# A change to a kernel

A Trainium2 kernel in raw Bass. Each change is traced through the code before it is run; then its result is given, and at the end why.

## The inputs

From the reference program:

~~~python
D_MODEL = 1024
BATCH = 1
SEQ = 256
DEPTH = 1
MIX_WIDTH = D_MODEL
POOL_WIDTH = MIX_WIDTH // 2
POOL_WINDOWS = (2, 4, 8, 16)
N_POOL_GROUPS = len(POOL_WINDOWS)
POOL_GROUP_WIDTH = POOL_WIDTH // N_POOL_GROUPS
ATTN_WIDTH = MIX_WIDTH - POOL_WIDTH
HEAD_DIM = 64
N_HEADS = ATTN_WIDTH // HEAD_DIM
IN_WIDTH = POOL_WIDTH + 3 * ATTN_WIDTH + N_HEADS
D_FF = 4 * D_MODEL
BLOCK_Q = 128
LN_EPS = 1e-5
NEG_INF = -1e30
ALPHA = float((2.0 * DEPTH) ** 0.25)
BETA = float((8.0 * DEPTH) ** -0.25)
DEPTH_2 = 2
N_MIXERS = 4
EPS = 1e-6
D_FF_2 = 2816
REL_BUCKETS = 32
REL_MAX_DIST = 2048
REL_HEADS = 8
A_HEADS = 8
A_HEAD_DIM = D_MODEL // A_HEADS
IDX_HEADS = 8
IDX_DIM = 64
TOPK_MAX = 256
Q_BLOCK = 128
A_SPLITS = (D_MODEL, 2 * D_MODEL, 3 * D_MODEL,
            3 * D_MODEL + IDX_HEADS * IDX_DIM,
            3 * D_MODEL + IDX_HEADS * IDX_DIM + IDX_DIM)
A_IN = 3 * D_MODEL + IDX_HEADS * IDX_DIM + IDX_DIM + IDX_HEADS
B_CHUNK = 128
B_HALF = 3 * D_MODEL
B_GROUPS = 8
def setup_inputs(seed=0):
    out = dict(first_inputs(seed))
    for name, value in second_inputs(seed + 1).items():
        if name != "x":
            out[name + "_2"] = value
    return out
def setup_inputs(seed=0):
    import zlib
    import numpy as np
    out = dict(_drawn_inputs(seed))
    spreads = {}
    factors = {'b_b_in_2': 3.995, 'b_ln_g_2': 3.398, 'b_ln_b_2': 8.0, 'b_b_sp_2': 3.303}
    for name, (base, spread) in spreads.items():
        noise = np.random.default_rng([zlib.crc32(name.encode()), seed]).standard_normal(out[name].shape)
        drawn = base * np.exp(spread * noise) if base else spread * noise
        out[name] = __import__('jax').numpy.asarray(drawn.astype(out[name].dtype))
    for name, factor in factors.items():
        out[name] = (out[name] * factor).astype(out[name].dtype)
    return out
~~~

## The kernel

This version passes the check below. Parts that the changes do not touch are left out, as marked.

~~~python
from collections import namedtuple
from contextlib import ExitStack
import numpy as np
import concourse.bass as bass
from concourse import mybir
F32 = mybir.dt.float32
F32R = mybir.dt.float32r
ACT = mybir.ActivationFunctionType
ALU = mybir.AluOpType
AX_X = mybir.AxisListType.X
P = 128
SEQ = 256
TT = SEQ // P
D = 1024
KD = D // P
N = 512
# ... lines 17 to 19 left out
VW = 1024
VRING = 2
WIDTH = 512
HEADS = 8
# ... lines 24 to 30 left out
LN_EPS, EPS = 1e-5, 1e-6
MASKED, TAKEN = -1e30, -3e38
BUCKETS, MAX_DIST = 32, 2048
# ... lines 34 to 63 left out
Fused = namedtuple("Fused", "chunks tiles rows s lead start up down gated")
Unit = namedtuple("Unit", "kind m i last to factor wait")
def fused_shape(first, end, chunks, tiles):
    rows = tiles // 2
    s = 2 + rows
    return Fused(
        chunks=chunks, tiles=tiles, rows=rows, s=s, lead=RING - s,
        start=first + 2 + RING - s,
        up=[first] + [first + 2 + s * c for c in range(chunks)],
        down=[first + 4 + s * c for c in range(chunks - 1)] + [end - rows],
        gated=tiles == 2)
def build(nc, dr):
    with ExitStack() as ctx:
# ... lines 77 to 80 left out
        def sem(name):
            return ctx.enter_context(nc.semaphore(name))
        def stage(name, signals, first=0, count=0):
            return namedtuple(name, "first end " + signals)(
                first, first + count, *[sem(f"{name}_{s}") for s in signals.split()])
# ... lines 86 to 89 left out
        h = sb("h", [P, TT, D])
        xt = sb("xt", [P, 2, KD, SEQ], F32R)
        hid = sb("hid", [P, 2 * N])
        ht = sb("ht", [P, 2, 2, 4, SEQ], F32R)
        hlf = also("hlf", [P, 2, 1024], 4096)
# ... lines 95 to 97 left out
        reg = sb("reg", [P, 7168])
# ... lines 99 to 101 left out
        st = sb("st", [P, 264])
        acc = ctx.enter_context(nc.psum_tensor("acc", [P, 4, N], F32))
        mm = ctx.enter_context(nc.psum_tensor("mm", [P, 2, N], F32))
        tp = ctx.enter_context(nc.psum_tensor("tp", [P, 2, N], F32))
        SQ, RSTD, VAR, MV, BN, WI, PSC, BF, LRSTD = 0, 2, 4, 6, 10, 82, 106, 110, 166
        GAIN, BU = 192, 240
        CQ, MX, NEG, RS, REC, HALF, TOP = 112, 128, 132, 168, 148, 152, 156
        U1, V1, QT1, KT1, CF, NCF, GZ, GE = 0, 1024, 2048, 3072, 4096, 4352, 4608, 4864
        JUNK = 5120
        POOLW, BUCK, TABLE, REL, ONES = 5120, 5632, 6016, 6400, 6656
        QT2, KT2, V2, KI, SCORE, SEL = 0, 2048, 4096, 6144, 6400, 6656
        VB, WSP = 0, 6144
        raw_loaded = [sem(f"raw_loaded{i}") for i in range(RAW)]
        vec_loaded = [sem(f"vec_loaded{i}") for i in range(VRING)]
        hi_done, lo_done, slab_used = sem("hi_done"), sem("lo_done"), sem("slab_used")
        const_loaded, half_set, idr_ready = sem("const_loaded"), sem("half_set"), sem("idr_ready")
        small_loaded, bands_loaded, h_loaded = sem("small_loaded"), sem("bands_loaded"), sem("h_loaded")
        x_loaded, x_hi, x_lo = [sem("x_loaded0"), sem("x_loaded1")], sem("x_hi"), sem("x_lo")
        table_ready, table_copied = sem("table_ready"), sem("table_copied")
# ... lines 121 to 137 stand in the diff
            gain = GAIN + 8 * (i - 1) if 1 <= i <= 6 else None
            return Norm(order, 4 * i, TT * max(i - 1, 0), max(i - 1, 0), gain, split_to, *norm_sems)
        at = [0]
        def slabs(n):
            at[0] += n
            return dict(first=at[0] - n, count=n)
        w_in = stage("w_in", PROJ, **slabs(9))
        gates = stage("gates", "z_ready abs_ready exp_ready ln_ready cf_ready nc_hi nc_ready cq_ready")
        pool = stage("pool", "d_ready d_copied y_ready y_scaled hi_ready xt_ready")
        att1 = stage("att1", ATT)
        w_out = stage("w_out", "acc_ready", **slabs(4))
        l0 = stage("l0", LAYER)
        mlp = stage("mlp", "unit_ready crossed evac hid_ready hi_ready ht_ready acc_ready", **slabs(4 * (DFF1 // 512)))
        l1 = stage("l1", LAYER)
# ... lines 152 to 155 left out
        a_out = stage("a_out", "acc_ready", **slabs(4))
# ... lines 157 to 159 left out
        vln = stage("vln", LAYER + " done")
        mixb = stage("mixb", FUSED + " mix_ready", **slabs(4 * (HALF_B // 512)))
        ffd = stage("ffd", FUSED, **slabs(3 * (DFF2 // 256)))
# ... lines 163 to 165 left out
        f_ffa, f_ffb, f_ffc, f_ffd = (fused_shape(s.first, s.end, DFF2 // 256, 2) for s in (ffa, ffb, ffc, ffd))
        n0, n1, n2, n3, n4, n5, n6, n7 = (norm_stage(i, order, end) for i, (order, end) in enumerate((
# ... lines 168 to 170 left out
        def unit_list(stg, parts):
            out, m, ready = [], stg.first, 0
            for kind, dest, step, factor in parts:
                for i in range(1 if kind == "wide" else 2):
                    last = kind == "wide" or i == 1
                    ready += not last
                    out.append(Unit(
                        kind=kind, m=m, i=i, last=last, to=None if dest is None else dest + i * step,
                        factor=factor,
                        wait=(slab_used, m + (1 if kind == "wide" else 2)) if last
# ... lines 181 to 186 left out
        A_UNITS = unit_list(a_in, [("tokens", V2, D, None), ("wide", 0, 0, None), ("turned", None, 0, None),
                                   ("turned", QT2, N, None), ("turned", QT2 + D, N, None),
                                   ("turned", KT2, N, None), ("turned", KT2 + D, N, None),
                                   ("tokens", V2 + N, D, None)])
# ... lines 191 to 196 left out
        GROUPS = [(t, hh) for t in range(TT) for hh in range(2)]
        ptf, att = hlf[:, 0, :], hlf[:, 1, :]
        nc_hi, nc_lo = ht[0:HEADS, 0, 1, 2, :], ht[0:HEADS, 0, 1, 3, :]
        def scores_of(g):
            pair = acc[:, 2 * (g % 2):2 * (g % 2) + 2, :].rearrange("p b (i n) -> p (b i) n", i=2)
            return pair[:, :, 0:P * (GROUPS[g][0] + 1)]
        def half_of(head):
            return 64 * (head % 4 // 2), (2 * (head // 4) + head % 2) * SEQ
        def by_head(ap):
            return ap.rearrange("p (i n) -> p i n", i=4)
        def place_of(g):
            return N * g if GROUPS[g][0] == 0 else 0
# ... lines 209 to 215 stand in the diff
            else:
                eng.wait_ge(src.acc_ready, ready)
        def unit_done(eng, stg, f, c, i):
            if i == 0:
                eng.wait_ge(stg.unit_ready, c + 1)
            else:
                eng.wait_ge(slab_used, f.up[c] + 2)
        def split_by(stg, f, c, i):
# ... lines 224 to 228 left out
        def unit_buf(c, i):
            return hid[:, i * N:(i + 1) * N]
# ... lines 231 to 238 left out
        def _(sp):
            def load(m):
                if m >= RAW:
                    sp.wait_ge(lo_done, m - RAW + 1)
                sp.dma_start(raw[:, m % RAW, :], dr["slabs"][m]).then_inc(raw_loaded[m % RAW], 16)
            for m in range(RAW):
                if m < 2:
                    sp.dma_start(hlf[:, m, :], dr["x_turned"][:, m, :]).then_inc(x_loaded[m], 16)
                load(m)
            for m in range(RAW, SLABS):
# ... lines 249 to 255 stand in the diff
        @block.gpsimd
        def _(pq):
            def load_vec(v, free, count):
                if free is not None:
                    pq.wait_ge(free, count)
                src = dr["vectors"][v]
# ... lines 262 to 272 stand in the diff
                for t in range(TT):
                    power(n, SQ + t, EPS, t, n.sq_ready, n.tiles, RSTD)
            pq.dma_start(idf[:, :], dr["identity"]).then_inc(const_loaded, 16)
            pq.dma_start(causal[:, :], dr["causal"]).then_inc(const_loaded, 16)
            for place, name in ((reg[0:BUCKETS, BUCK:BUCK + DISTS], "buckets"),
                                (reg[0:BUCKETS, REL:REL + HEADS], "rel_table"),
                                (reg[:, POOLW:POOLW + 4 * P], "pool_w"),
                                (st[:, PSC:PSC + 4], "pool_scale"),
                                (st[0:HEADS, BF:BF + 1], "b_f"),
                                (st[:, GAIN:GAIN + 48], "gains"),
                                (st[:, BU:BU + 24], "bias_u")):
                pq.dma_start(place, dr[name]).then_inc(small_loaded, 16)
            nc.gpsimd.memset(st[:, HALF:HALF + 1], -0.5).then_inc(half_set, 1)
            pq.wait_ge(gates.z_ready, 1)
            pq.dma_start(h[:, :, :].rearrange("p t d -> p (t d)")[:, 0:12 * P], dr["bands"])\
# ... lines 288 to 290 left out
            pq.wait_ge(table_copied, 1)
            pq.dma_start(dr["table"], reg[0:HEADS, TABLE:TABLE + DISTS]).then_inc(table_stored, 16)
            pq.wait_ge(pool.d_ready, 2)
            for t in range(TT):
                pq.dma_start(h[:, t, :], dr["x"][t * P:(t + 1) * P, :]).then_inc(h_loaded, 16)
            pq.wait_ge(half_set, 1)
            for t in range(TT):
                power(l0, MV + 2 * t + 1, LN_EPS, t, l0.var_ready)
            load_vec(2, n0.sum_ready, n0.groups + 4)
            load_vec(3, n0.sum_ready, n0.groups + 4)
            pq.wait_ge(table_stored, 16)
            table, tables = dr["table"], dr["tables"]
            pq.dma_start(tables, bass.AP(tensor=table.tensor, offset=table.offset,
                                         ap=[[0, P], [1, HEADS * DISTS]])).then_inc(tables_stored, 16)
            b_sp = dr["b_sp"]
            pq.dma_start(bspb[:, :, :].rearrange("p g n -> p (g n)"),
                         bass.AP(tensor=b_sp.tensor, offset=b_sp.offset, ap=[[0, P], [1, 8 * P]]))\
              .then_inc(bsp_loaded, 16)
            for t in range(TT):
                power(l1, MV + 2 * t + 1, LN_EPS, t, l1.var_ready)
                power(n1, SQ + t, EPS, t, n1.sq_ready, n1.tiles, RSTD)
            load_vec(4, n1.sum_ready, n1.groups + 4)
            load_vec(5, n1.sum_ready, n1.groups + 4)
            rms(n2)
            pq.wait_ge(n2.sum_ready, n2.groups + 4)
            pq.wait_ge(tables_stored, 16)
            pq.dma_start(htf[:, :].rearrange("p (i n) -> p i n", i=HEADS),
# ... lines 318 to 320 left out
            rms(n3)
            pq.wait_ge(n3.sum_ready, n3.groups + 4)
            pq.dma_start(reg[:, WSP:WSP + 8 * P], dr["w_sp"]).then_inc(wsp_loaded, 16)
            pq.wait_ge(wsp_loaded, 16)
            w_sp = reg[:, WSP:WSP + 8 * P].rearrange("p (g n) -> p g n", g=8)
            nc.gpsimd.affine_select(out=w_sp, in_=w_sp, compare_op=ALU.is_ge, fill=0.0, base=0,
                                    pattern=[[0, 8], [1, P]], channel_multiplier=-1).then_inc(wsp_masked, 1)
            rms(n4)
            rms(n5)
            load_vec(6, b_in.evac, 4)
            pq.wait_ge(n5.sum_ready, n5.groups + 4)
            rows = dr["vectors"][FIRST_GATE]
            pq.dma_start(htf[:, :], bass.AP(tensor=rows.tensor, offset=rows.offset, ap=[[0, P], [1, 2 * VW]]))\
              .then_inc(gate_loaded, 16)
            load_vec(7, b_in.evac, 8)
            load_vec(8, b_in.evac, 12)
            for t in range(TT):
                power(vln, MV + 2 * t + 1, EPS, t, vln.var_ready)
            load_vec(9, vln.done, 8)
# ... lines 340 to 346 stand in the diff
                act.wait_ge(raw_loaded[m % RAW], 16 * (m // RAW + 1))
                if m >= RING:
                    act.wait_ge(slab_used, m - RING + 1)
                nc.scalar.activation(whi[:, m % RING, :], raw[:, m % RAW, :], ACT.Copy).then_inc(hi_done, 1)
            splits = Splits(hi, SLABS)
            def tp_to_xt(ready, g, k, t, done):
                act.wait_ge(ready, g + 1)
                nc.scalar.activation(xt[:, 0, k:k + 4, t * P:(t + 1) * P], by_head(tp[:, g % 2, :]),
                                     ACT.Copy).then_inc(done, 1)
            def xt_hi(n, g):
                j, t = n.order[g]
                act.wait_ge(n.tp_ready, n.groups + g + 1)
                to, src = xt[:, 0, 4 * j:4 * j + 4, t * P:(t + 1) * P], by_head(acc[:, 2 * t + j, :])
                if n.gain is None:
                    ins = nc.scalar.activation(to, src, ACT.Copy)
                else:
                    for k in range(4):
                        at = n.gain + 4 * j + k
                        ins = nc.scalar.activation(to[:, k, :], src[:, k, :], ACT.Copy, scale=st[:, at:at + 1])
                ins.then_inc(n.hi_ready, 1)
            def square(n, t):
                act.wait_ge(n.sum_ready, n.groups + max(g for g in range(4) if n.order[g][1] == t) + 1)
                if t > 0:
                    act.wait_ge(n.sq_ready, n.tiles + t)
                nc.scalar.activation(reg[:, JUNK:JUNK + D], h[:, t, :], ACT.Square,
                                     scale=D ** -0.5, accum_out=st[:, SQ + t:SQ + t + 1])\
                  .then_inc(n.sq_ready, 1)
            def norm(n, squares=True):
                for g in range(4):
                    xt_hi(n, g)
                    if g == 1 and n.order is BY_TILE:
                        if squares:
                            square(n, 0)
                        splits.upto(min(splits.next + 1, n.split_to))
                    if g == 3 and n.order is BY_HALF:
                        splits.upto(min(splits.next + 1, n.split_to))
                        square(n, 0)
                    if g == 3 and squares:
                        square(n, 1)
            def rb_copy(n):
                act.wait_ge(n.row_ready, n.rows + 1)
                nc.scalar.activation(rb[:, :], acc[:, 0, 0:SEQ], ACT.Copy).then_inc(n.rb_ready, 1)
            def fused(stg, f, n, gate):
                def crossed(c, i):
# ... lines 391 to 394 left out
                    nc.scalar.activation(halves_of(unit_buf(c, i)), pair[:, :, SEQ:N], ACT.Copy)\
                      .then_inc(stg.crossed, 1)
                def hidden_hi(c, i):
                    act.wait_ge(stg.hid_ready, 2 * c + i + 1)
                    if f.gated:
                        to, src = ht[:, c % 2, 0, i, :], unit_buf(c, i)[:, 0:SEQ]
                    else:
                        to = ht[:, c % 2, 0, 2 * i:2 * i + 2, :].rearrange("p q n -> p (q n)")
                        src = unit_buf(c, i)
                    nc.scalar.activation(to, src, ACT.Copy).then_inc(stg.hi_ready, 1)
# ... lines 405 to 440 left out
            def attention(a, tiles, base, end, between):
                def exps(g):
                    act.wait_ge(a.bias_ready, g + 1)
                    if g >= 2:
                        act.wait_ge(a.tp_ready, key_blocks(g))
                    keys = P * (GROUPS[g][0] + 1)
                    s = scores_of(g)
                    for i in range(4):
                        n, r = NEG + 4 * (g % 2) + i, RS + 4 * g + i
                        ins = nc.scalar.activation(
                            hid[:, place_of(g) + i * keys:place_of(g) + (i + 1) * keys],
                            s[:, i, :], ACT.Exp, bias=st[:, n:n + 1],
                            accum_out=st[:, r:r + 1])
                    ins.then_inc(a.p_ready, 1)
                def turned(g):
                    if g >= 2:
                        act.wait_ge(a.pv_ready, g)
                    for kb in range(GROUPS[g][0] + 1):
                        n = key_blocks(g) + kb
                        act.wait_ge(a.tp_ready, n + 1)
                        nc.scalar.activation(ptf[:, place_of(g) + kb * N:place_of(g) + (kb + 1) * N],
                                             tp[:, n % 2, :], ACT.Copy).then_inc(a.pt_ready, 1)
# ... lines 463 to 480 left out
            for j in range(2):
                act.wait_ge(x_loaded[j], 16)
                nc.scalar.activation(xt[:, 0, 4 * j:4 * j + 4, :].rearrange("p k n -> p (k n)"),
                                     hlf[:, j, :], ACT.Copy).then_inc(x_hi, 1)
# ... lines 485 to 487 left out
            nc.scalar.activation(idr[:, :], idf[:, :], ACT.Copy).then_inc(idr_ready, 1)
            for n, u in enumerate(IN_UNITS):
                if n == GATE_UNIT + 2:
# ... lines 491 to 494 left out
                    nc.scalar.activation(e, e, ACT.Exp, scale=-1.0).then_inc(gates.exp_ready, 1)
                    act.wait_ge(gates.exp_ready, 1)
                    nc.scalar.activation(e, e, ACT.Ln, bias=1.0).then_inc(gates.ln_ready, 1)
                if n == GATE_UNIT + 4:
                    act.wait_ge(gates.cf_ready, 1)
                    nc.scalar.activation(nc_hi, reg[0:HEADS, NCF:NCF + SEQ], ACT.Copy).then_inc(gates.nc_hi, 1)
                splits.upto(u.m + RING)
            def pooled():
                splits.upto(w_in.end + RING)
                act.wait_ge(pool.y_scaled, 4)
                nc.scalar.activation(xt[:, 0, 0:4, :].rearrange("p k n -> p (k n)"), htf[:, 1024:2048],
                                     ACT.Copy).then_inc(pool.hi_ready, 1)
# ... lines 507 to 512 left out
            def relus(g):
# ... lines 514 to 517 left out
                nc.scalar.activation(by_head(hlf[:, g % 2, 0:keys]), scores_of(g), ACT.Relu, scale=DI ** -0.5)\
# ... lines 519 to 525 left out
            attention(att2, D // P, 0, a_in.end, lambda: None)
# ... lines 527 to 529 left out
            fused(ffc, f_ffc, n4, silu_gate(ffc))
            norm(n5)
            for n, u in enumerate(B_UNITS):
                splits.upto(u.m + RING)
                if n == 1:
                    rb_copy(n5)
                v = reg[:, u.to:u.to + N]
                act.wait_ge(b_in.evac, n + 1)
                nc.scalar.activation(v, v, ACT.Gelu_apprx_tanh).then_inc(b_in.gelu_ready, 1)
# ... lines 539 to 546 stand in the diff
            def step(ins):
                steps[0] += 1
                ins.then_inc(vector_step, 1)
                dve.wait_ge(vector_step, steps[0])
            def lo(m):
                dve.wait_ge(hi_done, m + 1)
                nc.vector.tensor_tensor(wlo[:, m % RING, :], raw[:, m % RAW, :], whi[:, m % RING, :],
                                        ALU.subtract).then_inc(lo_done, 1)
            splits = Splits(lo, SLABS)
            def half(t, j):
                return h[:, t, j * N:(j + 1) * N]
            def vec_of(v, width=VW, start=0):
                return vec[:, v % VRING, start:start + width]
            def vec_wait(v):
                dve.wait_ge(vec_loaded[v % VRING], 16 * (v // VRING + 1))
            def tp_to_xt(ready, g, k, t, done):
                dve.wait_ge(ready, g + 1)
                nc.vector.tensor_tensor(xt[:, 1, k:k + 4, t * P:(t + 1) * P], by_head(tp[:, g % 2, :]),
                                        xt[:, 0, k:k + 4, t * P:(t + 1) * P], ALU.subtract).then_inc(done, 1)
            def layer(l, n, src, t, v):
                acc_done(dve, src, 2 if src is w_out else 1, t == 1)
                for j in range(2):
                    step(nc.vector.scalar_tensor_tensor(half(t, j), half(t, j), ALPHA, acc[:, 2 * t + j, :],
                                                        ALU.mult, ALU.add))
                for j in range(2):
                    step(nc.vector.bn_stats(st[:, BN + 6 * j:BN + 6 * j + 6], half(t, j)))
                nc.vector.bn_aggr(st[:, MV + 2 * t:MV + 2 * t + 2],
                                  st[:, BN:BN + 12].rearrange("p (c s) -> p c s", s=6)).then_inc(l.var_ready, 1)
                dve.wait_ge(l.var_ready, t + 1)
                vec_wait(v)
                vec_wait(v + 1)
                for j in range(2):
                    step(nc.vector.scalar_tensor_tensor(half(t, j), half(t, j), st[:, MV + 2 * t:MV + 2 * t + 1],
                                                        vec_of(v, N, j * N), ALU.subtract, ALU.mult))
                dve.wait_ge(l.rstd_ready, t + 1)
                for j in range(2):
                    ins = nc.vector.scalar_tensor_tensor(
                        half(t, j), half(t, j), st[:, LRSTD + t:LRSTD + t + 1], vec_of(v + 1, N, j * N),
                        ALU.mult, ALU.add)
                    ins.then_inc(n.sum_ready, 1)
            def rms(n, t, v):
                vec_wait(v)
                dve.wait_ge(n.sum_ready, n.groups + 2 * t + 2)
                dve.wait_ge(n.rstd_ready, n.tiles + t + 1)
                for j in range(2):
                    nc.vector.scalar_tensor_tensor(xn_tile(t)[:, j * N:(j + 1) * N], half(t, j),
                                                   st[:, RSTD + t:RSTD + t + 1], vec_of(v, N, j * N),
                                                   ALU.mult, ALU.mult).then_inc(xn_ready, 1)
            def add_acc(n, src, g, factor, ready, last):
                j, t = n.order[g]
                acc_done(dve, src, ready, last)
                nc.vector.scalar_tensor_tensor(half(t, j), acc[:, 2 * t + j, :], factor, half(t, j),
                                               ALU.mult, ALU.add).then_inc(n.sum_ready, 1)
            def xt_lo(n, g):
                j, t = n.order[g]
                dve.wait_ge(n.hi_ready, n.groups + g + 1)
                place = slice(4 * j, 4 * j + 4), slice(t * P, (t + 1) * P)
                to, hi = xt[:, 1, place[0], place[1]], xt[:, 0, place[0], place[1]]
                src = by_head(acc[:, 2 * t + j, :])
                if n.gain is None:
                    ins = nc.vector.tensor_tensor(to, src, hi, ALU.subtract)
                else:
                    for k in range(4):
                        at = n.gain + 4 * j + k
                        ins = nc.vector.scalar_tensor_tensor(to[:, k, :], src[:, k, :], st[:, at:at + 1],
                                                             hi[:, k, :], ALU.mult, ALU.subtract)
                ins.then_inc(n.xt_ready, 1)
            def norm(n, src, factor):
                add_acc(n, src, 0, factor, 1, False)
                add_acc(n, src, 1, factor, 2, False)
# ... lines 617 to 622 left out
            def fused(stg, f, n, unit):
                def taken(c, i):
                    dve.wait_ge(stg.crossed, 2 * c + i + 1)
                    pair = pair_of(stg, i)
                    nc.vector.tensor_tensor(halves_of(unit_buf(c, i)), pair[:, :, 0:SEQ],
                                            halves_of(unit_buf(c, i)), ALU.add).then_inc(stg.evac, 1)
                    dve.wait_ge(stg.evac, 2 * c + i + 1)
                def scaled(c, i):
                    for b in range(2):
                        x = unit_buf(c, i)[:, b * SEQ:(b + 1) * SEQ]
                        nc.vector.tensor_tensor(x, x, rb[:, :], ALU.mult).then_inc(stg.scaled, 1)
                def hidden_lo(c, i):
                    dve.wait_ge(stg.hi_ready, 2 * c + i + 1)
                    if f.gated:
                        x = unit_buf(c, i)[:, 0:SEQ]
                        hi, to = ht[:, c % 2, 0, i, :], ht[:, c % 2, 1, i, :]
                    else:
                        x = unit_buf(c, i)
                        hi, to = (ht[:, c % 2, part, 2 * i:2 * i + 2, :].rearrange("p q n -> p (q n)")
                                  for part in range(2))
                    nc.vector.tensor_tensor(to, x, hi, ALU.subtract).then_inc(stg.ht_ready, 1)
                splits.upto(f.start - f.gated)
                for c in range(f.chunks):
# ... lines 646 to 662 left out
                    for i in range(2):
# ... lines 664 to 667 left out
                        last = f.gated and (c, i) == (f.chunks - 1, 1)
# ... lines 669 to 691 left out
            def squared_unit(c, i):
                x = unit_buf(c, i)
                nc.vector.scalar_tensor_tensor(x, x, 0.0, x, ALU.max, ALU.mult).then_inc(mlp.hid_ready, 1)
            def mixed_unit(c, i):
# ... lines 696 to 705 left out
                nc.vector.tensor_tensor(x, mixed_of(c, i), x, ALU.mult).then_inc(mixb.hid_ready, 1)
            def normalize_v(c, t):
# ... lines 708 to 716 left out
                dve.wait_ge(vln.rstd_ready, t + 1)
# ... lines 718 to 720 left out
                nc.vector.scalar_tensor_tensor(x, x, st[:, LRSTD + t:LRSTD + t + 1], shift, ALU.mult, ALU.add)\
                  .then_inc(vln.done, 1)
            def attention(a, width, tiles, base, end, post, between, filler):
                def maxima(g):
# ... lines 725 to 736 left out
                    else:
                        nc.vector.tensor_scalar(neg, mx, -1.0, None, ALU.mult).then_inc(a.bias_ready, 1)
                def scaled(g):
# ... lines 740 to 742 left out
                    if g == 2:
                        dve.wait_ge(a.xtp_ready, tiles // 4)
# ... lines 745 to 772 left out
            def evacuate(stg, n, u):
                dve.wait_ge(*u.wait)
                if u.kind == "wide" and stg is w_in:
                    nc.vector.tensor_scalar(reg[0:HEADS, GZ:GZ + SEQ], mm[0:HEADS, n % 2, 0:SEQ],
                                            st[0:HEADS, BF:BF + 1], None, ALU.add).then_inc(gates.z_ready, 1)
# ... lines 778 to 788 left out
                to = hid[:, u.i * N:(u.i + 1) * N] if queries else reg[:, u.to:u.to + N]
                if stg is a_in and u.kind == "tokens":
                    if n < 2:
                        dve.wait_ge(n2.rstd_ready, n2.tiles + u.i + 1)
# ... lines 793 to 844 left out
            def pooled():
# ... lines 846 to 857 left out
                dve.wait_ge(pool.hi_ready, 1)
                nc.vector.tensor_tensor(xt[:, 1, 0:4, :].rearrange("p k n -> p (k n)"), htf[:, D:2 * D],
                                        xt[:, 0, 0:4, :].rearrange("p k n -> p (k n)"), ALU.subtract)\
                  .then_inc(pool.xt_ready, 1)
            attention(att1, DH1, WIDTH // P, WIDTH // P, w_in.end, mask_diagonal, pooled,
                      lambda: None)
            dve.wait_ge(h_loaded, 16 * TT)
# ... lines 865 to 875 left out
            def index(g):
# ... lines 877 to 880 left out
                for i in range(4):
                    rel = hlf[:, g % 2, i * keys:(i + 1) * keys]
                    w = WI + 8 * t + 4 * hh + i
                    if hh == 0 and i == 0:
                        step(nc.vector.tensor_scalar(score, rel, st[:, w:w + 1], 0.0, ALU.mult, ALU.add))
                    elif i < 3:
                        step(nc.vector.scalar_tensor_tensor(score, rel, st[:, w:w + 1], score,
                                                            ALU.mult, ALU.add))
                    else:
                        nc.vector.scalar_tensor_tensor(score, rel, st[:, w:w + 1], score, ALU.mult, ALU.add)\
                          .then_inc(idx.rel_used, 1)
                        dve.wait_ge(idx.rel_used, g + 1)
            def select(t, part):
                keys = P * (t + 1)
                score, sel = reg[:, SCORE:SCORE + keys], reg[:, SEL + t * SEQ:SEL + t * SEQ + keys]
                if part == 0:
                    diagonal = reg[:, SCORE + keys - P:SCORE + keys]
                    step(nc.vector.tensor_tensor(diagonal, diagonal, causal[:, :], ALU.add))
                for r in range(TOPK // 16):
                    step(nc.vector.max(out=st[:, TOP:TOP + 8], in_=score))
                    step(nc.vector.match_replace(out=score, in_to_replace=st[:, TOP:TOP + 8],
# ... lines 902 to 904 left out
                step(nc.vector.tensor_scalar(sel, score, TAKEN / 2, MASKED, ALU.is_gt, ALU.mult))
                diagonal = reg[:, SEL + t * SEQ + keys - P:SEL + t * SEQ + keys]
                step(nc.vector.tensor_tensor(diagonal, diagonal, causal[:, :], ALU.add))
# ... lines 908 to 915 left out
            def bias_and_select(g, s):
# ... lines 917 to 919 left out
                step(nc.vector.scalar_tensor_tensor(s, s, DH2 ** -0.5, bias, ALU.mult, ALU.add))
                sel = reg[:, SEL + t * SEQ:SEL + t * SEQ + keys]
                step(nc.vector.tensor_tensor(s, s, spread(sel, [[0, 4], [1, keys]]), ALU.add))
            attention(att2, DH2, D // P, 0, a_in.end, bias_and_select,
# ... lines 924 to 930 left out
            def stats(n):
# ... lines 932 to 934 left out
                return nc.vector.bn_stats(st[:, at:at + 6], reg[:, u.to:u.to + N])
            for n, u in enumerate(B_UNITS):
                vec_wait(4 + n // 4)
                dve.wait_ge(*u.wait)
                if n < 2:
                    dve.wait_ge(n5.rstd_ready, n5.tiles + n + 1)
                nc.vector.scalar_tensor_tensor(reg[:, u.to:u.to + N], mm[:, n % 2, :],
                                               st[:, RSTD + u.i:RSTD + u.i + 1],
                                               vec_of(4 + n // 4, N, (n // 2 % 2) * N), ALU.mult, ALU.add)\
# ... lines 944 to 946 left out
                    stats(n - 1)
            step(stats(len(B_UNITS) - 1))
            for t in range(TT):
                nc.vector.bn_aggr(st[:, MV + 2 * t:MV + 2 * t + 2],
                                  st[:, BN + 36 * t:BN + 36 * t + 36].rearrange("p (c s) -> p c s", s=6))\
                  .then_inc(vln.var_ready, 1)
            normalize_v(0, 0)
            normalize_v(0, 1)
# ... lines 955 to 964 stand in the diff
                nc.tensor.matmul(out, a[0], b[0], start=first, stop=False)
                nc.tensor.matmul(out, a[0], b[1], start=False, stop=False)
                return nc.tensor.matmul(out, a[1], b[0], start=False, stop=last)
            def x_tile(k, t):
                return [xt[:, i, k, t * P:(t + 1) * P] for i in range(2)]
            def x_all(k):
                return [xt[:, i, k, :] for i in range(2)]
            def col(m, k, start=0, n=N):
                return [w[:, m % RING, k * N + start:k * N + start + n] for w in (whi, wlo)]
            def row(m, k, half):
                return [w[:, m % RING, k * D + half * N:k * D + (half + 1) * N] for w in (whi, wlo)]
            def wide(m, k, start, n):
                return [w[:, m % RING, k * SEQ + start:k * SEQ + start + n] for w in (whi, wlo)]
            def token_part(bank, m, t, ks, ready=None, release=False):
                for k in ks:
# ... lines 980 to 982 left out
                    if release and k % 4 == 3:
                        ins.then_inc(slab_used, 1)
                if ready is not None:
                    ins.then_inc(ready, 1)
            def token_unit(bank, m, t, last, ready):
                token_part(bank, m, t, range(KD), None if last else ready, last)
            def project(stg, n, u):
                if n >= 2:
                    if stg is not w_in or n - 2 < GATE_UNIT:
                        pe.wait_ge(stg.evac, n - 1)
                    elif n - 2 == GATE_UNIT:
# ... lines 994 to 996 left out
                if u.kind == "tokens":
                    token_unit(n % 2, u.m, u.i, u.last, stg.unit_ready)
                elif u.kind == "turned":
                    for j in range(2):
                        for k in range(KD):
# ... lines 1002 to 1006 left out
                            if u.last and j == 1 and k % 4 == 3:
                                ins.then_inc(slab_used, 1)
                    if not u.last:
                        ins.then_inc(stg.unit_ready, 1)
                else:
# ... lines 1012 to 1014 left out
                    ins.then_inc(slab_used, 1)
            def out_part(stg, t, j, half):
# ... lines 1017 to 1019 left out
                for k in range(2):
                    ins = product(acc[:, 2 * t + half, :], x_tile(2 * j + k, t), row(m, k, half),
                                  j == 0 and k == 0, j == n - 1 and k == 1)
                return ins
            def out_slab(stg, t, j):
# ... lines 1025 to 1028 left out
                for k in range(2):
                    for half in range(2):
                        ins = product(acc[:, 2 * t + half, :], x_tile(2 * j + k, t), row(m, k, half),
                                      j == 0 and k == 0, j == n - 1 and k == 1)
                        if t == 0 and j == n - 1 and k == 1:
                            ins.then_inc(stg.acc_ready, 1)
                if t == 1:
                    ins.then_inc(slab_used, 1)
            def turn_group(n, g):
                j, t = n.order[g]
                pe.wait_ge(n.sum_ready, n.groups + g + 1)
# ... lines 1040 to 1042 left out
                ins.then_inc(n.tp_ready, 1)
            def x_ready(n, j, t):
                pe.wait_ge(n.xt_ready, n.groups + n.order.index((j, t)) + 1)
            def turn_rstd(n):
                pe.wait_ge(n.rstd_ready, n.tiles + TT)
# ... lines 1048 to 1062 left out
            def fused(stg, f, norm, following=None):
                last = f.chunks - 1
# ... lines 1065 to 1095 left out
                def up(c, i):
# ... lines 1097 to 1101 left out
                    for b in range(2):
                        for part in range(2):
                            ins = across(bank(i, b), f.up[c], at_of(i, b), range(4 * part, 4 * part + 4))
                            if i == 1 and b == 1:
                                ins.then_inc(slab_used, 1)
                    if i == 0:
                        ins.then_inc(stg.unit_ready, 1)
                def up_by_half():
# ... lines 1110 to 1115 left out
                    across(bank(1, 1), f.up[0], at_of(1, 1), range(4)).then_inc(slab_used, 1)
# ... lines 1117 to 1121 left out
                    across(bank(1, 1), f.up[0], at_of(1, 1), range(4, KD)).then_inc(slab_used, 1)
                def up_by_tile():
                    for t in range(TT):
# ... lines 1125 to 1134 left out
                    ins.then_inc(slab_used, 2)
                def down(c, q, t, half):
                    m = f.down[c] + q // 2
                    pe.wait_ge(lo_done, m + 1)
                    pe.wait_ge(stg.ht_ready, 2 * c + (q if f.gated else q // 2) + 1)
                    return product(acc[:, 2 * t + half, :], [ht[:, c % 2, part, q, t * P:(t + 1) * P] for part in range(2)],
                                   row(m, q % 2, half), c == 0 and q == 0, c == last and q == f.tiles - 1)
                def downs(c, i):
                    for q in [i] if f.gated else [2 * i, 2 * i + 1]:
                        for t in range(TT):
                            for half in range(2):
                                ins = down(c, q, t, half)
                        if i == 1:
                            ins.then_inc(slab_used, 1)
                        if stg is mixb and q == 2 * i:
                            spatial(c + 1, i)
                def tail_by_half():
                    rest = [(c, q) for c in ((last - 1, last) if f.gated else (last,)) for q in range(f.tiles)]
                    for c, q in rest:
                        for t in range(TT):
                            ins = down(c, q, t, 0)
                            if (c, q) == rest[-1]:
                                ins.then_inc(stg.acc_ready, 1)
                    for n, (c, q) in enumerate(rest):
                        ins = down(c, q, 0, 1)
                        if n == 1:
                            turn_group(following, 0)
                    ins.then_inc(stg.acc_ready, 1)
                    turn_group(following, 1)
                    for n, (c, q) in enumerate(rest):
                        if n == 3:
                            turn_group(following, 2)
                        ins = down(c, q, 1, 1)
                        if q % 2 == 1:
                            ins.then_inc(slab_used, 1)
                def tail_by_tile():
                    rest = [(c, q) for c in (last - 1, last) for q in range(f.tiles)]
                    for t in range(TT):
                        for c, q in rest:
                            if following is not None and t == 1 and (c, q) in rest[-2:]:
                                turn_group(following, rest.index((c, q)) - len(rest) + 2)
                            for half in range(2):
                                ins = down(c, q, t, half)
                            if t == 1 and q % 2 == 1:
# ... lines 1179 to 1184 stand in the diff
                    up(0, 1)
                    spatial(0, 0)
                    spatial(0, 1)
                elif norm.order is BY_TILE and norm is not n3:
                    up_by_tile()
                else:
                    up_by_half()
                if norm is not None and norm.gain is not None:
                    turn_rstd(norm)
                by_half = following is not None and following.order is BY_HALF
                for c in range(1, f.chunks):
                    up(c, 0)
                    if stg is mixb and c == 1:
                        pe.wait_ge(stg.hid_ready, 2)
                    if c < last or (by_half and not f.gated):
                        downs(c - 1, 0)
                    up(c, 1)
                    if c < last or (by_half and not f.gated):
# ... lines 1203 to 1208 stand in the diff
                tiles = HEADS * width // P
                def scores(g):
                    t, hh = GROUPS[g]
                    if g >= 2:
                        pe.wait_ge(a.p_ready, g - 1)
                    for i in range(4):
                        if a is att1 and (g, i) == (3, 3):
                            turn_att(0)
                        ins = score(scores_of(g)[:, i, :], t, 4 * hh + i, P * (t + 1))
                    ins.then_inc(a.sc_ready, 1)
                def turn_probs(g):
                    t, hh = GROUPS[g]
                    pe.wait_ge(a.p_ready, g + 1)
                    for kb in range(t + 1):
# ... lines 1223 to 1225 left out
                        if g == 2 and kb < tiles // 4:
                            pe.wait_ge(a.xt_ready, kb + 1)
                        for i in range(4):
                            p = place_of(g) + (i * (t + 1) + kb) * P
                            ins = nc.tensor.transpose(tp[:, n % 2, i * P:(i + 1) * P], hid[:, p:p + P],
                                                      idf[:, :])
                        ins.then_inc(a.tp_ready, 1)
# ... lines 1233 to 1244 left out
                def turn_att(t):
                    pe.wait_ge(a.att_ready, 2 * t + 2)
                    for j in range(tiles // 4):
                        g = tiles // 4 * t + j
                        if g >= 2:
                            pe.wait_ge(a.xt_ready, g - 1)
# ... lines 1251 to 1266 left out
                if a is att1:
                    pe.wait_ge(pool.xt_ready, 1)
                turn_probs(2)
                pe.wait_ge(a.xt_ready, tiles // 4)
# ... lines 1271 to 1278 left out
                if a is att2:
                    pe.wait_ge(a.xt_ready, tiles // 4 + 1)
                if a is att1:
                    out_slab(out, 1, 0)
                    out_slab(out, 1, 1)
                    pe.wait_ge(a.xt_ready, tiles // 2)
# ... lines 1285 to 1289 left out
                for half in range(2):
                    for j in range(2):
                        ins = out_part(out, 1, j, half)
                        if half == 1:
                            ins.then_inc(slab_used, 1)
                pe.wait_ge(a.xt_ready, tiles // 2)
# ... lines 1296 to 1298 left out
                out_part(out, 1, 3, 0).then_inc(out.acc_ready, 1)
                out_part(out, 1, 2, 1).then_inc(slab_used, 1)
                turn_group(following, 2)
                out_part(out, 1, 3, 1).then_inc(slab_used, 1)
            for j in range(2):
                pe.wait_ge(x_lo, j + 1)
                pe.wait_ge(lo_done, j + 1)
                for t in range(TT):
                    for k in range(4 * j, 4 * j + 4):
                        ins = product(mm[:, t, :], x_tile(k, t), col(j, k % 4), k == 0, k == KD - 1)
                    if t == 1:
                        ins.then_inc(slab_used, 1)
# ... lines 1311 to 1419 left out
            def spatial(c, i):
                pe.wait_ge(vln.done, 2 * c + 2)
# ... lines 1422 to 1433 left out
def bands():
    s, to = np.arange(P)[:, None], np.arange(P)[None, :]
# ... lines 1436 to 1443 left out
def bucket_rows():
    d = np.maximum(SEQ - 1 - np.arange(DISTS), 0)
    half = BUCKETS // 2
# ... lines 1447 to 1449 left out
def kernel(**inputs):
# ... lines 1451 to 1461 left out
    def ffn(l, i):
        up, down = a["ffn_w_in_2"][l, i], a["ffn_w_out_2"][l, i]
# ... lines 1464 to 1490 left out
    s, to = np.arange(P)[None, :], np.arange(P)[:, None]
# ... lines 1492 to 1518 left out
~~~

## The check

Each version is built for the chip and then run in the instruction-level simulator with its race detector on. The run must end, and the outputs must be finite and agree with the reference within bounds. A version can fail by a data race, a semaphore race, a deadlock, NaN or inf, wrong values, a read of memory that it has not written, or a refusal by the build. The simulator fills memory that was never written with NaN and refuses most reads of bytes that still belong to an earlier tile. The race detector takes semaphore waits and drains, with what follows from them, as order. Queue order serves between TensorE's matmuls and transposes, except in the row-tile case below; on another engine it does not order a compute instruction's write after an earlier compute instruction's read, whatever the distance. It also counts as data races, when nothing orders them, two engines on one PSUM bank and 32-partition quadrant, reads included; two matmuls from different row tiles of one tiling mode into one bank and quadrant; and two Pool instructions in which different Q7 cores both read or both write the same 16 partitions, the cores being counted from each operand's start partition. A wait on an engine's compute instruction covers its earlier compute instructions. Most reads of SBUF or PSUM bytes last written under another tensor's name are refused, padding included.

## Change 1, to the kernel above

~~~diff
--- before.py
+++ after.py
@@ -121,17 +121,18 @@
         table_stored, tables_stored = sem("table_stored"), sem("tables_stored")
         bias_loaded, wsp_loaded, wsp_masked = sem("bias_loaded"), sem("wsp_loaded"), sem("wsp_masked")
         bsp_loaded, gate_loaded = sem("bsp_loaded"), sem("gate_loaded")
-        vector_step, stored = sem("vector_step"), sem("stored")
-        LAYER = "var_ready eps_added rstd_ready"
+        vector_step, pool_step, stored = sem("vector_step"), sem("pool_step"), sem("stored")
+        LAYER = "var_ready rstd_ready"
         FUSED = "unit_ready crossed evac scaled gate_ready hid_ready hi_ready ht_ready acc_ready"
         PROJ = "unit_ready evac"
         ATT = ("sc_ready bias_ready p_ready tp_ready pt_ready pv_ready att_ready "
                "xtp_ready hi_ready xt_ready")
-        NORM = ("sum_ready tp_ready hi_ready xt_ready sq_ready eps_added rstd_ready "
+        NORM = ("sum_ready tp_ready hi_ready xt_ready sq_ready rstd_ready "
                 "row_ready rb_ready")
         Norm = namedtuple("Norm", "order groups tiles rows gain split_to " + NORM)
         norm_sems = [sem(f"norm_{s}") for s in NORM.split()]
-        xn_ready = sem("xn_ready")
+        first_sum, product_ready = sem("first_sum"), sem("product_ready")
+        xn_ready, xn_ready_act = sem("xn_ready"), sem("xn_ready_act")
         BY_TILE = [(0, 0), (1, 0), (0, 1), (1, 1)]
         BY_HALF = [(0, 0), (0, 1), (1, 0), (1, 1)]
         def norm_stage(i, order, split_to=0):
@@ -209,7 +210,7 @@
         def key_blocks(g):
             return sum(t + 1 for t, _ in GROUPS[:g])
         def xn_tile(t):
-            return hid[:, :] if t == 0 else hlf[:, 1, :]
+            return hid[:, :] if t == 0 else reg[:, 0:D]
         def acc_done(eng, src, ready, last):
             if last:
                 eng.wait_ge(slab_used, src.end)
@@ -249,7 +250,10 @@
                 load(m)
             for t in range(TT):
                 for j in range(2):
-                    sp.wait_ge(xn_ready, 2 * t + j + 1)
+                    if (t, j) == (1, 1):
+                        sp.wait_ge(xn_ready_act, 1)
+                    else:
+                        sp.wait_ge(xn_ready, 2 * t + j + 1)
                     sp.dma_start(dr["out"][t * P:(t + 1) * P, j * N:(j + 1) * N],
                                  xn_tile(t)[:, j * N:(j + 1) * N]).then_inc(stored, 16)
             sp.wait_ge(stored, 16 * 2 * TT)
@@ -262,11 +266,13 @@
                 pq.dma_start(vec[:, v % VRING, :],
                              bass.AP(tensor=src.tensor, offset=src.offset, ap=[[0, P], [1, VW]]))\
                   .then_inc(vec_loaded[v % VRING], 16)
+            steps = [0]
             def power(n, value, eps, t, ready, base=0, to=LRSTD):
                 pq.wait_ge(ready, base + t + 1)
+                steps[0] += 1
                 nc.gpsimd.tensor_scalar(st[:, VAR + t:VAR + t + 1], st[:, value:value + 1], eps, None,
-                                        ALU.add).then_inc(n.eps_added, 1)
-                pq.wait_ge(n.eps_added, base + t + 1)
+                                        ALU.add).then_inc(pool_step, 1)
+                pq.wait_ge(pool_step, steps[0])
                 nc.gpsimd.tensor_tensor(st[:, to + t:to + t + 1], st[:, VAR + t:VAR + t + 1],
                                         st[:, HALF:HALF + 1], ALU.pow).then_inc(n.rstd_ready, 1)
             def rms(n):
@@ -340,7 +346,19 @@
             load_vec(10, vln.done, 8)
             load_vec(11, vln.done, 12)
             rms(n6)
-            rms(n7)
+            power(n7, SQ, EPS, 0, n7.sq_ready, n7.tiles, RSTD)
+            pq.wait_ge(first_sum, 1)
+            steps[0] += 1
+            nc.gpsimd.tensor_scalar(st[:, VAR:VAR + 1], st[:, VAR + 1:VAR + 2], EPS, None, ALU.add)\
+              .then_inc(pool_step, 1)
+            pq.wait_ge(pool_step, steps[0])
+            pq.wait_ge(n7.sq_ready, n7.tiles + 2)
+            steps[0] += 1
+            nc.gpsimd.tensor_tensor(st[:, VAR + 1:VAR + 2], st[:, VAR:VAR + 1], st[:, SQ + 1:SQ + 2], ALU.add)\
+              .then_inc(pool_step, 1)
+            pq.wait_ge(pool_step, steps[0])
+            nc.gpsimd.tensor_tensor(st[:, RSTD + 1:RSTD + 2], st[:, VAR + 1:VAR + 2], st[:, HALF:HALF + 1], ALU.pow)\
+              .then_inc(n7.rstd_ready, 1)
         @block.scalar
         def _(act):
             def hi(m):
@@ -539,8 +557,16 @@
             fused(mixb, f_mix, None, gelu_gate)
             norm(n6)
             fused(ffd, f_ffd, n6, silu_gate(ffd))
-            for t in range(TT):
-                square(n7, t)
+            square(n7, 0)
+            act.wait_ge(n7.sq_ready, n7.tiles + 1)
+            for j, to, done in ((0, VAR + 1, first_sum), (1, SQ + 1, n7.sq_ready)):
+                act.wait_ge(n7.sum_ready, n7.groups + j + 3)
+                nc.scalar.activation(reg[:, JUNK + j * N:JUNK + (j + 1) * N], h[:, 1, j * N:(j + 1) * N], ACT.Square,
+                                     scale=D ** -0.5, accum_out=st[:, to:to + 1]).then_inc(done, 1)
+            act.wait_ge(product_ready, 1)
+            act.wait_ge(n7.rstd_ready, n7.tiles + 2)
+            x = xn_tile(1)[:, N:D]
+            nc.scalar.activation(x, x, ACT.Copy, scale=st[:, RSTD + 1:RSTD + 2]).then_inc(xn_ready_act, 1)
         @block.vector
         def _(dve):
             steps = [0]
@@ -955,10 +981,20 @@
             fused(mixb, f_mix, n5, mixed_unit)
             norm(n6, mixb, 1.0)
             fused(ffd, f_ffd, n6, gated_unit(ffd))
-            for t in range(TT):
-                for j in range(2):
-                    add_acc(n7, ffd, 2 * t + j, 0.5, 1, t == 1)
-                rms(n7, t, 11)
+            for j in range(2):
+                add_acc(n7, ffd, j, 0.5, 1, False)
+            rms(n7, 0, 11)
+            for j in range(2):
+                add_acc(n7, ffd, 2 + j, 0.5, 2, j == 1)
+                dve.wait_ge(n7.sum_ready, n7.groups + 3 + j)
+                if j == 0:
+                    step(nc.vector.tensor_tensor(xn_tile(1)[:, 0:N], half(1, 0), vec_of(11, N, 0), ALU.mult))
+                else:
+                    nc.vector.tensor_tensor(xn_tile(1)[:, N:D], half(1, 1), vec_of(11, N, N), ALU.mult)\
+                      .then_inc(product_ready, 1)
+            dve.wait_ge(n7.rstd_ready, n7.tiles + 2)
+            x = xn_tile(1)[:, 0:N]
+            nc.vector.tensor_scalar(x, x, st[:, RSTD + 1:RSTD + 2], None, ALU.mult).then_inc(xn_ready, 1)
         @block.tensor
         def _(pe):
             def product(out, a, b, first, last):
@@ -1179,6 +1215,19 @@
                                 ins.then_inc(slab_used, 1)
                         if t == 0:
                             ins.then_inc(stg.acc_ready, 1)
+                def tail_at_end():
+                    rest = [(c, q) for c in (last - 1, last) for q in range(f.tiles)]
+                    for c, q in rest:
+                        for half in range(2):
+                            ins = down(c, q, 0, half)
+                    ins.then_inc(stg.acc_ready, 1)
+                    for c, q in rest:
+                        ins = down(c, q, 1, 0)
+                    ins.then_inc(stg.acc_ready, 1)
+                    for c, q in rest:
+                        ins = down(c, q, 1, 1)
+                        if q % 2 == 1:
+                            ins.then_inc(slab_used, 1)
                 if stg is mixb:
                     up(0, 0)
                     pe.wait_ge(b_in.evac, len(B_UNITS))
@@ -1203,6 +1252,8 @@
                         downs(c - 1, 1)
                 if by_half:
                     tail_by_half()
+                elif following is None:
+                    tail_at_end()
                 else:
                     tail_by_tile()
             def attention(a, score, value, width, out, between, filler, following, v_ready):
~~~

### Trace

1. Hunks in order.
   - Semaphores: `eps_added` leaves `LAYER` and `NORM`; `pool_step`, `first_sum`, `product_ready`, `xn_ready_act` are new.
   - `xn_tile(1)` moves from `hlf[:, 1, :]` to `reg[:, 0:D]`.
   - SP: store (1,1) waits on `xn_ready_act`.
   - `power` uses the shared counter `pool_step`.
   - Pool: `rms(n7)` becomes one `power` plus three hand-written ops on VAR, VAR+1, SQ+1, RSTD+1.
   - ACT: tile 1 is squared in halves, and a final scaled Copy works on `reg[:, N:D]`.
   - DVE: tile 1 is added half by half, multiplied by the gain, and its first half is scaled.
   - PE: `tail_at_end` runs when `following is None`, using acc banks 0 to 3.

2. Does any printed line still name `eps_added`? Only `power` did, and it is changed. At least four semaphores go and four arrive, so the limit comes no nearer. `steps = [0]` is local to the Pool function and precedes the first `power` call.

3. `pool_step`: the first `power` makes steps 1, increments to 1 and waits 1; the second does the same with 2. Every incrementing Pool op is followed by a wait on the exact total before the next increment. The three late ops follow this too, except the pow, which increments `rstd_ready`. One producer, no early crossing.

4. Counts for n7: groups 28, tiles 12. `square(n7, 0)` waits `sum_ready` 30 and raises `sq_ready` to 13. Pool `power(n7, SQ, EPS, 0, ...)` waits 12+0+1 = 13 and raises `rstd_ready` to 13. ACT j=0 waits `sum_ready` 31, writes VAR+1 and raises `first_sum` to 1; j=1 waits 32, writes SQ+1 and raises `sq_ready` to 14. Pool waits 1, then 14, and its pow gives `rstd_ready` 14. DVE and ACT both wait 14. All match, given n7 ordered by tile: the old loop's `2 * t + j` followed by `rms(n7, t, 11)` needed that.

5. Can Pool overwrite VAR while its own pow for tile 0 still reads it? Queue order does not serve there. The pow raises `rstd_ready` to 13; DVE waits that in `rms(n7, 0, 11)` before `add_acc` of group 2; its `sum_ready` 31 lets ACT run, and ACT raises `first_sum`, which Pool waits for. The pow's completion is thus ahead of the write.

6. ACT writes VAR+1 as accumulator output. The last reader was Pool's pow for n6, tile 1. n6 has a gain, so PE runs `turn_rstd`, waiting `rstd_ready` tiles+2; later PE increments reach DVE through ffd's `acc_ready`, then ACT through `sum_ready`. The same chain covers SQ+1 and RSTD+1. Pool's later write of VAR+1 follows `first_sum` (write against write) and a `pool_step` wait for its own read of VAR+1.

7. Arithmetic: each half gives the sum of (x·D^-0.5)². VAR = first + EPS, VAR+1 = VAR + second, and pow with -0.5 yields the reciprocal root. EPS enters once. The product of h and gain, then rstd, equals the former order apart from rounding.

8. JUNK: `square(n7, 0)` writes `reg` 5120..6143, and ACT then waits 13. The halves write 5120..5631 and 5632..6143, disjoint from each other. They do not touch 0..1023.

9. Who last used `reg[:, 0:D]`? It is VB, the normalized values: written by DVE and ACT (gelu, which DVE's later use waits on), read by PE in `spatial` during mixb. DVE first writes `reg[:, 0:N]` after `acc_ready` 2, a PE increment later than every spatial matmul; a wait on PE covers its earlier instructions. The gate lines of ffd are left out. Should they touch `reg`, those units have reached `ht_ready`, since `down` waits `2 * c + q + 1` up to the last unit before `acc_ready` 1. The name remains `reg`, and all 1024 columns are written before the DMAs.

10. `hid` for tile 0: DVE waits `acc_ready` 1, raised after `down(last, 1, 0, half)` waited for all `ht_ready`. The hidden reads by DVE and, through `hi_ready`, ACT are finished. Unaltered in substance.

11. `tail_at_end` with chunks last-1 and last, tiles 2: tile 0 runs over four (c, q), banks 0 and 1, `acc_ready` 1. Tile 1 half 0 goes to bank 2 over four, `acc_ready` 2. Half 1 goes to bank 3, with `slab_used` raised at q=1 twice. The former tail also raised it twice, so `src.end` is reached at the last matmul. Each (t, half) sees the same (c, q) order, and the stop flag falls on the last of each.

12. Do DVE reads collide with PE? While PE writes bank 2, DVE reads banks 0 and 1. While PE writes bank 3, DVE reads bank 2. Group 3 reads bank 3 after `slab_used` end. The Trainium skill's PSUM page puts the collision at bank and quadrant; the banks differ.

13. Might the late release stop the slabs? The tile 0 pass already needs `lo_done` of both last down slabs before any of the tail's releases, in the old and new tails alike. If mlp also passes no `following` (its call is left out), it only gains an extra `acc_ready`, while its `layer` waits 1 for tile 0 and the slab end for tile 1; that holds.

14. DVE tile 1: j=0 adds, waits 31, multiplies into `reg[:, 0:N]` through `step`, which waits. j=1 adds, waits 32, multiplies into `reg[:, N:D]` and raises `product_ready`. Vector 11 was waited in `rms(n7, 0, 11)`. The later in-place scale reads bytes settled by the step. ACT waits `product_ready` and 14 before its in-place Copy. ACT reading h beside DVE reading h is harmless.

15. SP: `xn_ready` reaches 1, 2 from tile 0 and 3 from DVE's last op; (1,1) waits `xn_ready_act` 1. `stored` totals 64, as waited.

16. Cycle check: Pool gives 13 before waiting `first_sum`; DVE needs 13 before group 2; ACT needs group 2 for `first_sum`; DVE needs 14 only after both products. No cycle.

17. Operands: ACT Copy with a `[P, 1]` scale already stands in `xt_hi`; DVE `tensor_scalar` with a `[P, 1]` scalar and None stands in `evacuate`; Pool touches SBUF only. Inputs start at partition 0.

18. Weighing: no fault found. The riskiest access is Pool's rewrite of VAR after its own pow read, closed by `pq.wait_ge(first_sum, 1)` through DVE's `dve.wait_ge(n.rstd_ready, n.tiles + t + 1)`. The remaining doubt lies in left-out lines. The forecast is a pass.

Verdict before the run: it passes the check (chance of passing: 90 in 100).

### Result

The version passed the check. It also gave the right result on a Trainium2 chip.

## Why change 1 passed

A near version failed with a data race:

~~~text
RaceCondition: Single-core race (core 0)
WRITE(hlf_49) without proper synchronization with prior op READ(ht) which is PE instruction #7350, but this WRITE is only synchronized with PE instructions through #7341.
Prior Instruction I-14177 :  PE Matmult out=[dt.float32@acc_set+1536:[[2048, 128], [1, 512]]] in=[dt.float32r@whi_set+6656:[[12288, 128], [1, 512]], dt.float32r@ht_set+1152:[[4096, 128], [1, 128]]] start_tensor_calc=False stop_tensor_calc=False tile_size=(128, 128) tile_position=(0, 0) 
[cut]
~~~

From that version to this one:

~~~diff
--- before.py
+++ after.py
@@ -211,5 +211,5 @@
             return sum(t + 1 for t, _ in GROUPS[:g])
         def xn_tile(t):
-            return hid[:, :] if t == 0 else hlf[:, 1, :]
+            return hid[:, :] if t == 0 else reg[:, 0:D]
         def acc_done(eng, src, ready, last):
             if last:
~~~

The likeliest place to break is the destination of tile 1. After the second `acc_ready`, DVE multiplies half 0 into `xn_tile(1)[:, 0:N]` while TensorE still runs the bank 3 loop `ins = down(c, q, 1, 1)`, which reads `ht`. Nothing orders that write after those reads. What keeps it right is `reg[:, 0:D]`, since `down` reads only `ht`, `whi` and `wlo`.

The near version differs only in `hlf[:, 1, :]`. The message shows `hlf` lying on `ht`. Its prior read writes `acc_set+1536`, which is bank 3, and reads `ht_set+1152`: 1024 + 128, so buffer 0, part 1, q 0, tile 1. With 2816 / 256 = 11 chunks, the last chunk is c = 10 and 10 % 2 = 0, which fits. Bank 3 takes 4 × 3 = 12 matmuls. If #7341 ends bank 2, #7350 is the ninth, the third product of c = 10, q = 0. The writing instruction is not named; it is likely that first DVE multiply. The rule, from the check: a write needs semaphore order after another engine's read. Whether the near version goes wrong on a chip was not run.

Before the change, tile 1's `rms` followed an add that waited for `slab_used` at `src.end`, hence for every `down`, so `hlf` was safe.

The trace in hindsight. Step 9 decided it: it showed the old uses of `reg[:, 0:D]` finished before `acc_ready` 2 and that PE does not read it in the tail. The recount agrees: groups 28, tiles 12, `sq_ready` 13 and 14, `sum_ready` 30 to 32, `stored` 64. Step 18 named Pool's rewrite of VAR as the riskiest access; that is ordered as stated, but the near version shows the tighter spot was the destination written beside bank 3's matmuls. Step 9 rested partly on left-out gate and `spatial` lines, and step 13 on the unseen call for `mlp`. The pass settles both doubts for the checker, and the chip run gave the right result.

To carry over. When a consumer is released before the last matmuls of a phase, check that its output buffer does not alias an operand those remaining matmuls still read, even if the old, later release made that buffer safe.
